# A change to a kernel

A Trainium2 kernel in raw Bass. Each change is traced through the code before it is run; then its result is given, and at the end why.

## The inputs

From the reference program:

~~~python
D_MODEL = 1024
BATCH = 1
SEQ = 512
DEPTH = 1
ATTN_WIDTH = D_MODEL // 2
ATTN_HEAD_DIM = 64
ATTN_QK_DIM = ATTN_HEAD_DIM // 2
ATTN_HEADS = ATTN_WIDTH // ATTN_HEAD_DIM
POOL_WIDTH = D_MODEL // 4
POOL_WINDOWS = (2, 4, 8, 16)
POOL_GROUPS = len(POOL_WINDOWS)
POOL_GROUP_DIM = POOL_WIDTH // POOL_GROUPS
CONV_WIDTH = D_MODEL // 4
CONV_GROUPS = 4
CONV_K = 3
MIX_WIDTH = ATTN_WIDTH + POOL_WIDTH + CONV_WIDTH
IN_WIDTH = 3 * ATTN_WIDTH + POOL_WIDTH + 3 * CONV_WIDTH
D_FF = ((8 * D_MODEL // 3 + 255) // 256) * 256
Q_BLOCK = 128
EPS = 1e-6
HEAD_DIM = 64
NA_HEADS = 8
NB_HEADS = 8
NB_KV_HEADS = 2
GRID_W = 64
NA_KH_MAX = 8
NA_KW = 16
WIN = 128
BLOCK = 128
ROPE_THETA = 10000.0
D_FF_2 = 2816
WIDTH_A = NA_HEADS * HEAD_DIM
WIDTH_BQ = NB_HEADS * HEAD_DIM
WIDTH_BKV = NB_KV_HEADS * HEAD_DIM
D_IN = 3 * WIDTH_A + WIDTH_BQ + 2 * WIDTH_BKV + 2 * D_MODEL
_drawn_inputs = setup_inputs
def setup_inputs(seed=0):
    out = dict(first_inputs(seed))
    for name, value in second_inputs(seed + 1).items():
        if name != "x":
            out[name + "_2"] = value
    return out
def setup_inputs(seed=0):
    import zlib
    import numpy as np
    out = dict(_drawn_inputs(seed))
    spreads = {}
    factors = {'lambda_q1': 8.0,
     'lambda_k1': 8.0,
     'lambda_q2': 5.505,
     'lambda_k2': 8.0,
     'ffn1_norm_2': 6.576,
     'mix_norm_2': 8.0,
     'na_rpb_2': 8.0,
     'sink_logit_2': 8.0,
     'ffn2_norm_2': 19.583,
     'final_norm_2': 7.539}
    for name, (base, spread) in spreads.items():
        noise = np.random.default_rng([zlib.crc32(name.encode()), seed]).standard_normal(out[name].shape)
        drawn = base * np.exp(spread * noise) if base else spread * noise
        out[name] = __import__('jax').numpy.asarray(drawn.astype(out[name].dtype))
    for name, factor in factors.items():
        out[name] = (out[name] * factor).astype(out[name].dtype)
    return out
~~~

## The kernel

This version passes the check below. Parts that the changes do not touch are left out, as marked.

~~~python
from contextlib import ExitStack, contextmanager
import concourse.bass as bass
import numpy as np
from concourse import mybir
P = 128
T = 512
D = 1024
KD = D // P
TT = T // P
FF = 2816
KF = FF // P
HALF = KF // 2
H = 8
DQ1 = 32
DH = 64
GRID = 64
# ... lines 17 to 37 left out
SH1, SC1, GT1, SH2, SC2, GT2 = (KD * j for j in range(6))
# ... lines 39 to 50 left out
    key = np.arange(GRID)[None, :]
# ... lines 52 to 67 left out
        self.n, self.i, self.slope = 0, None, 0
# ... lines 69 to 72 left out
def repeat(eng, times, slopes):
    before = [(c, c.n, s) for c, s in slopes]
    with eng.Fori(0, times) as i:
        for c, _, s in before:
            c.i, c.slope = i, s
        yield i
    for c, n, s in before:
        assert c.n - n == s, (c.n - n, s)
        c.n, c.i = n + s * times, None
def program(nc, ins, out):
    ctx = ExitStack()
    with ctx:
# ... lines 85 to 108 left out
        h_hi = place("h_hi", [P, KD, T], F32R)
# ... lines 110 to 132 left out
        rs = place("rs", [P, T])
# ... lines 134 to 149 left out
        (x_scaled, h_full), _ = region(OVER + 3 * T * BYTES, BIG, [(n, [P, 2, T], F32) for n in ("x_scaled", "h_full")])
# ... lines 151 to 155 left out
        (q1, k1, v1_hi, v1_lo, wt_hi, wt_lo, o1, p1, alibi, dist), at1 = region(BIG, BIG_END, [
            ("q1", [P, 4, T], F32), ("k1", [P, 4, T], F32), ("v1_hi", [P, TT, T], F32R),
            ("v1_lo", [P, TT, T], F32R), ("wt_hi", [P, 2, TT, 2 * P], F32R),
            ("wt_lo", [P, 2, TT, 2 * P], F32R), ("o1", [P, 4, T], F32), ("p1", [P, 3, 2, T], F32),
            ("alibi", [P, 2, 2 * T - P], F32), ("dist", [P, 2 * T - P], F32)])
        y_side = place("y_side", [P, 4, T], F32, at1)
# ... lines 162 to 168 left out
        (cos_sb, sin_sb, band, near_mask, yb_lo, kb), BIG2 = region(OVER, BIG, [
            ("cos_sb", [P, T], F32), ("sin_sb", [P, T], F32),
            ("band", [P, 3 * P], F32), ("near_mask", [P, GRID], F32), ("yb_lo", [P, 4, T], F32R),
            ("kb", [P, T], F32)])
        (qa, ka, va_hi, va_lo, qb, vb_hi, vb_lo, near, wt2_hi, wt2_lo, za, p2), _ = region(BIG2, END, [
            ("qa", [P, 4, T], F32), ("ka", [P, 4, T], F32), ("va_hi", [P, TT, T], F32R),
            ("va_lo", [P, TT, T], F32R), ("qb", [P, 4, T], F32), ("vb_hi", [P, TT, P], F32R),
            ("vb_lo", [P, TT, P], F32R), ("near", [P, 2, DR - 1, GRID], F32),
            ("wt2_hi", [P, 2, TT, 2 * P], F32R), ("wt2_lo", [P, 2, TT, 2 * P], F32R),
            ("za", [P, KD, T], F32), ("p2", [P, 3, T], F32)])
        size4 = 4 * T * BYTES
        ya_hi = place("ya_hi", [P, 4, T], F32R, BIG2)
        ya_lo = place("ya_lo", [P, 4, T], F32R, BIG2 + size4)
        m_hi = place("m_hi", [P, KD, T], F32R, BIG2 + 2 * size4)
        yb_hi = place("yb_hi", [P, 4, T], F32R, BIG2 + 4 * size4)
        WT_AT = BIG2 + 5 * size4 + 2 * TT * P * BYTES + 2 * (DR - 1) * GRID * BYTES
        m_lo = place("m_lo", [P, KD, T], F32R, WT_AT)
        (t_sa, t_sb, t_m), _ = region(WT_AT + 2 * size4 + KD * T * BYTES, END, [
            (n, [P, T], F32) for n in ("t_sa", "t_sb", "t_m")])
        o_tok = place("o_tok", [P, TT, D], at=BIG)
        psum = ctx.enter_context(nc.psum_tensor("psum", [P, 8, T], F32))
# ... lines 190 to 192 left out
        S_OUT1 = 20
        S_GU = [28, 88, 198]
        S_DN = [72, 132, 242]
        S_PROJ2, S_QB, S_MIX2 = 148, 154, 158
        S_MERGE, S_OUT2 = 174, 190
        N_SLABS = 258
        MOD_STEP = {8: SH2 // KD, 20: SC2 // KD}
        UN1, UN2 = 32, 64
# ... lines 201 to 220 left out
        w_high, w_ready, w_used = sem("w_high"), sem("w_ready"), sem("w_used")
        filled = [sem(f"bank_filled{b}") for b in range(8)]
        emptied = [sem(f"bank_emptied{b}") for b in range(8)]
# ... lines 224 to 226 left out
        h_high, h_whole, h_ready = sem("h_high"), sem("h_whole"), sem("h_ready")
        v_high = sem("v_high")
        alibi_set, expd, combined, wt_high = sem("alibi_set"), sem("expd"), sem("combined"), sem("wt_high")
# ... lines 230 to 233 left out
        scaled_x = sem("scaled_x")
# ... lines 235 to 237 left out
        roped, y2_high = sem("roped"), sem("y2_high")
        expd2, combined2, wt2_high, near_set = sem("expd2"), sem("combined2"), sem("wt2_high"), sem("near_set")
        sa_set, sb_set, merged, m_high, m_ready = sem("sa_set"), sem("sb_set"), sem("merged"), sem("m_high"), sem("m_ready")
        o_final, tok_set = sem("o_final"), [sem("tok_set0"), sem("tok_set1")]
        scored2, branch_set, t_set = sem("scored2"), sem("branch_set"), sem("t_set")
# ... lines 243 to 246 left out
        GEN = {"proj1": 0, "y": 1, "ffn0": 2, "ffn1": 3, "mix2": 4, "ffn2": 5}
        bank, before, full, free_at = {}, {}, {}, {}
        last_turn, n_full, n_free = {}, [0] * 8, [0] * 8
        def plan(name, b, complete=None, read=None):
            if complete is None:
                n_full[b] += 1
                complete = (filled[b], n_full[b])
            if read is None:
                n_free[b] += 1
                read = (emptied[b], n_free[b])
            bank[name], before[name], full[name], free_at[name] = b, last_turn.get(b), complete, read
            last_turn[b] = name
        def plan_slab(name, b, s, read=None):
# ... lines 260 to 281 left out
        for s_ in range(S_MIX1, S_OUT1):
            plan_slab(("slab", s_), 7, s_)
        plan(("pool", 0), 0)
        plan(("pool", 1), 1)
        plan("sub_sum", 7)
        for c in range(4):
# ... lines 288 to 294 stand in the diff
                plan(("scale", name), 7, read=(scale_set, nth))
        def plan_ffn(f):
# ... lines 297 to 300 left out
            if f == 0:
                plan(("mod", GT2 // KD), 7)
            for n in range(KD):
                plan_slab(("down", f, n), 2 + n % 2, S_DN[f] + 2 * n + 1,
# ... lines 305 to 317 stand in the diff
        for c in range(4):
            plan_slab(("qb", c), 7 if c % 2 == 0 else 5, S_QB + c, (roped, 3 + 2 * c))
            plan(("qb_turn", c), 4 if c % 2 == 0 else 6)
        for u in range(UN2):
            plan(("s2", u), u % 3, read=None if u < UN2 // 2 else (scored2, u + 1))
# ... lines 323 to 325 left out
        for s_ in range(S_MIX2, S_MERGE):
            plan_slab(("slab", s_), 3 if s_ % 2 else 7, s_)
        for n in range(KD):
            plan_slab(("gb", n), 0, S_MERGE + 2 * n, (sb_set, n + 1))
            plan(("a", n), 1, read=(branch_set, 2 * n + 1))
# ... lines 331 to 337 stand in the diff
            for half in range(2):
                plan(("fin", i, half), 2 * i + half)
        def along(value, n, i=None, step=1):
            v = value(n)
            return v if i is None else i * (value(n + step) - v) + v
        def slot_of(n, i=None, step=1):
            return bass.ds(n if i is None else i * step + n, 1)
        N_CONSTS = 7
        YS = [6, 7, 4, 5, 0, 1, 2, 3]
        KINDS1 = [("q", 1), ("k", 1), ("u", 0), ("u", 1), ("q", 2), ("k", 2), ("cg", 0), ("cg", 1),
                  ("q", 3), ("k", 3), ("xc", 0), ("xc", 1), ("bg", 0), ("bg", 1)]
        def unit2(u):
            windowed, v = u < UN2 // 2, u % (UN2 // 2)
            c, j, i = v // 8, v % 8 // 4, v % 4
            if windowed:
                return True, c, j, i, c + 4 * j, list(range(max(0, i - 1), min(TT, i + 2)))
            return False, c, j, i, 2 * c + j, list(range(TT))
        def exps2(u):
            return 2 * (u + 1) if u < UN2 // 2 else UN2 + u + 1 - UN2 // 2
        def wait_filled(eng, name, n=None, i=None, step=1):
            key = name if n is None else (*name, n)
            s_, v = full[key]
            if i is not None:
                v = along(lambda m: full[(*name, m)][1], n, i, step)
            eng.wait_ge(s_, v)
            return bank[key]
        def wait_emptied(eng, name):
            eng.wait_ge(*free_at[name])
        block = ctx.enter_context(nc.Block())
        @block.tensor
        def _(pe):
            def bank_of(name):
                return bank[name]
            def take(name, n=None, i=None, step=1):
                key = name if n is None else (*name, n)
                if i is not None:
                    key = (*name, n)
                    assert before[key] == (*name, n - step)
                    pe.wait_ge(free_at[key][0], along(lambda m: free_at[(*name, m)][1], n - step, i, step))
                elif before[key] is not None:
                    pe.wait_ge(*free_at[before[key]])
                return bank[key]
# ... lines 380 to 385 left out
            def await_slab(s, i=None, step=1):
                pe.wait_ge(w_ready, s + 1 if i is None else i * step + s + 1)
            def chunk(o, s, js, xs, ready=None, start=True, stop=True):
                last = None
                for n, (j, (b_hi, b_lo)) in enumerate(zip(js, xs)):
                    if ready is not None:
                        pe.wait_ge(ready[0], ready[1] + n + 1)
                    w = tile(s, j)
                    last = three(o, *w, b_hi, b_lo, start and n == 0, stop and n == len(js) - 1)
                return last
            hs = [(h_hi[:, k, :], h_lo[:, k, :]) for k in range(KD)]
# ... lines 397 to 430 left out
            def mod_columns(j):
                pe.wait_ge(consts_set, N_CONSTS)
                pe.wait_ge(mod_summed, j - 1)
                b = take(("mod", j))
                for n in range(KD):
                    last = pe.matmul(psum[:, b, n:n + 1], mod_acc[:, P * n:P * n + P], one_col, start=True, stop=True)
                last.then_inc(filled[b], 1)
            for s in range(S_V, S_V + 4):
                await_slab(s)
                for i in range(TT):
                    b = take(("v1", i)) if s == S_V else i
                    for j in range(2):
                        k = 2 * (s - S_V) + j
                        pe.wait_ge(h_ready, k + 1)
                        ts = slice(P * i, P * i + P)
                        ws = slice(T * j, T * j + T)
                        last = three(psum[:, b, :], h_hi[:, k, ts], h_lo[:, k, ts], w_hi[:, s % 2, ws],
                                     w_lo[:, s % 2, ws], k == 0, k == KD - 1)
                last.then_inc(w_used, 1)
            def whole(name, s, xs=hs, ready=None):
                await_slab(s)
# ... lines 452 to 460 stand in the diff
                    await_slab(s)
                    take(("slab", s))
                b = bank_of(("slab", s))
                last = chunk(psum[:, b, :], s, range(n * q, n * q + n), hs[n * q:n * q + n], None, q == 0, q == parts - 1)
                if q == parts - 1:
                    last.then_inc(w_used, 1)
            for t in range(UN1 + 4):
                if t < UN1:
                    h, i = t // 4, t % 4
                    c = h // 2
                    if t % 8 == 0:
                        wait_emptied(pe, ("slab", S_Q0 if c == 0 else S_MIX1 + 4 * (c - 1)))
# ... lines 473 to 500 left out
                if t in MOD_STEP:
                    mod_columns(MOD_STEP[t])
                if t == UN1:
                    pe.wait_ge(wpool_set, 1)
                    pe.wait_ge(pooled, 2)
                    for c2, src in enumerate((pool_d, pool_t)):
# ... lines 507 to 512 stand in the diff
                pe.wait_ge(o_squared, c + 1)
                for i in range(TT):
# ... lines 515 to 518 left out
            for c in range(4):
                b = take(("sub", c))
                for i in range(TT):
                    for j in range(2):
                        at = 8 * i + 2 * c + j
# ... lines 524 to 540 stand in the diff
                for m in range(kinds):
                    for i in range(TT):
                        last = pe.matmul(psum[:, b, 4 * m + i:4 * m + i + 1], acc[:, m, P * i:P * i + P], mean_d,
                                         start=True, stop=True)
                last.then_inc(filled[b], 1)
            def spread(key, col, ready):
                pe.wait_ge(cols_set, ready)
# ... lines 548 to 554 left out
            def ffn(f, between):
                s0 = S_GU[f]
                h0 = 8 * GEN[f"ffn{f}"]
                def pair(n, i=None):
                    for key, sl in (("gate", 0), ("up", 1)):
                        await_slab(s0 + 2 * n + sl, i, 2)
                        b = take((key, f), n, i)
                        chunk(psum[:, b, :], s0 + sl, range(KD), hs, (h_ready, h0)).then_inc(w_used, 1)
                        if n == 0 and sl == 0:
                            between()
# ... lines 565 to 676 left out
            def gates(n, i=None):
                await_slab(S_MERGE + 2 * n, i, 2)
                b = take(("gb",), n, i)
                chunk(psum[:, b, :], S_MERGE, range(KD), hs).then_inc(w_used, 1)
                await_slab(S_MERGE + 2 * n + 1, i, 2)
                b = take(("a",), n, i)
                chunk(psum[:, b, :], S_MERGE + 1, range(0, 4), ab[0]).then_inc(filled[b], 1)
                b = take(("b",), n, i)
                chunk(psum[:, b, :], S_MERGE + 1, range(4, 8), ab[1]).then_inc(w_used, 1)
# ... lines 686 to 786 left out
        def _(act):
# ... lines 788 to 798 left out
            def split_high(s, i=None, step=1):
                act.wait_ge(raw_landed[s % 2], along(lambda m: landed_at[m], s, i, step))
                if s >= 2:
                    act.wait_ge(w_used, s - 1 if i is None else i * step + s - 1)
                n = tiles_of(s) * P
                act.activation(w_hi[:, s % 2, 0:n], w_raw[:, s % 2, 0:n], ACT.Identity).then_inc(w_high, 1)
# ... lines 805 to 815 left out
            def keep_shift(j):
                b = wait_filled(act, ("shift", j))
                act.activation(mod_row[0:1, T * j:T * j + T], psum[0:1, b, :], ACT.Identity).then_inc(emptied[b], 1)
            keep_shift(0)
            for k in range(KD):
                b = wait_filled(act, ("xn", k))
                act.activation(xn_t[:, k, :], psum[:, b, :], ACT.Identity).then_inc(emptied[b], 1)
# ... lines 823 to 826 left out
            act.dma_start(dist[:, :], ins["k_dist"]).then_inc(dist_landed, 16)
            for k in range(KD):
# ... lines 829 to 836 stand in the diff
                        wait_emptied(act, ("s1", 4 * (h - 2) + 3, m))
                else:
                    act.wait_ge(dist_landed, 16)
# ... lines 840 to 846 stand in the diff
                act.activation(v1_hi[:, i, :], psum[:, b, :], ACT.Identity).then_inc(v_high, 1)
            def keep_q1(name, c):
                b = wait_filled(act, name)
                act.activation(q1[:, c, :], psum[:, b, :], ACT.Copy, scale=-float(DQ1) ** -0.5).then_inc(emptied[b], 1)
            def keep_k1(name, c):
                b = wait_filled(act, name)
                act.activation(k1[:, c, :], psum[:, b, :], ACT.Copy).then_inc(emptied[b], 1)
# ... lines 854 to 857 left out
            for t in range(UN1 + 5):
# ... lines 859 to 886 left out
                if t >= 6 and t % 2 == 0:
# ... lines 888 to 891 left out
                    act.activation(o1[r:r + DH, h // 2, 2 * P * a:2 * P * a + 2 * P], psum[r:r + DH, b, 0:2 * P], ACT.Copy)\
                       .then_inc(emptied[b], 1)
                if t < UN1:
                    if t % 4 == 0 and t // 4 + 1 < H:
                        alibi_table(t // 4 + 1)
                    for m in range(2):
                        wait_emptied(act, ("s1", t, m))
                        act.activation(p1[:, t % 3, m, :], p1[:, t % 3, m, :], ACT.Exp, bias=stat[:, t % 3, m:m + 1],
                                       scale=-1.0, accum_out=stat[:, t % 3, 2 + m:3 + m]).then_inc(expd, 1)
                if t == UN1:
                    act.wait_ge(w_used, S_OUT1)
                    for c in range(2):
                        wait_emptied(act, ("slab", S_MIX1 + KINDS1.index(("bg", c))))
                    for c in (2, 3):
                        act.activation(h_hi[:, 4 + c, :], y_side[:, c, :], ACT.Identity).then_inc(h_high, 1)
            for c in range(2):
# ... lines 908 to 919 stand in the diff
                act.wait_ge(y_set, c + 1)
                act.activation(h_hi[:, c, :], k1[:, c, :], ACT.Identity).then_inc(h_high, 1)
            def wait_summed(phase, n, i, kinds=1):
                v = SUM0 + SQUARES[phase] + kinds * (n - 1)
                act.wait_ge(summed, v if i is None else i * 2 * kinds + v)
            def square(n, i, m=0, scale=1.0):
                act.activation(sq[:, n % 2, m, :], x[:, slot_of(n, i, 2), :], ACT.Square, scale=scale).then_inc(squared, 1)
            def col_of(name, n, i, step):
                return vcol[:, slot_of(ROW_OF[name] + n, i, step)]
            def wait_new(phase, n, i, step):
                v = NEW_X[phase] + n + 1
                act.wait_ge(x_new, v if i is None else i * step + v)
            def next_h(n, i, step, col):
                act.activation(h_hi[:, slot_of(n, i, step), :], x[:, slot_of(n, i, step), :], ACT.Identity, scale=col)\
                   .then_inc(h_high, 1)
            def out_chunks(phase, s0, col=None):
                with repeat(act, KD // 2, []) as i:
                    for n in range(2):
                        wait_summed(phase, n, i)
                        split_high(s0 + n + 1, i, 2)
                        wait_new(phase, n, i, 2)
                        if col is not None:
                            next_h(n, i, 2, col_of(col, n, i, 2))
                        square(n, i)
            out_chunks("out1", S_OUT1)
            def root(name):
                b = wait_filled(act, ("sum", name))
                act.activation(rcol[:, 0:4], psum[:, b, 0:4], ACT.Sqrt, bias=eps).then_inc(emptied[b], 1)
            root("ffn0")
            act.wait_ge(mod_set, 2)
            for k in range(KD):
                act.wait_ge(scaled_x, k + 1)
                if k >= 2:
                    act.wait_ge(h_ready, 8 * GEN["ffn0"] + k - 1)
                for dst, done_ in ((h_full[:, k % 2, :], h_whole), (h_hi[:, k, :], h_high)):
                    act.activation(dst, x_scaled[:, k % 2, :], ACT.Identity, bias=modc[:, SH2 + k:SH2 + k + 1],
                                   scale=scale2[:, k:k + 1]).then_inc(done_, 1)
            def ffn(f, between, down, last=False):
                s0 = S_GU[f]
                def pair(n, i=None):
                    split_high(s0 + 2 * n + 1, i, 2)
                    if n == 0:
                        between()
                    if f == 0:
                        b = wait_filled(act, ("gate", f), n, i)
                        act.activation(t_silu[:, :], psum[:, b, :], ACT.Silu).then_inc(gate_act, 1)
                    else:
                        v = KF * (f - 1) + n + 1
                        act.wait_ge(gate_scaled, v if i is None else i + v)
                        act.activation(t_silu[:, :], t_gate[:, :], ACT.Silu).then_inc(gate_act, 1)
                    split_high(s0 + 2 * n + 2, i, 2)
                    v = KF * f + n + 1
                    act.wait_ge(hid_set, v if i is None else i + v)
                    act.activation(hid_hi[:, slot_of(n, i), :], t_hid[:, :], ACT.Identity).then_inc(hid_high, 1)
# ... lines 974 to 1020 left out
            for t in range(UN2 + 5):
# ... lines 1022 to 1024 left out
                if 0 <= u < UN2:
                    g, kts = u // 2, unit2(u)[5]
# ... lines 1027 to 1032 left out
                if t >= 6 and t % 2 == 0:
                    g = (t - 6) // 2
                    windowed, c, j = unit2(2 * g)[0:3]
                    r, a = DH * j, g % 2
                    y_ = yb_hi if windowed else ya_hi
                    b = wait_filled(act, ("o2", g))
                    act.activation(y_[r:r + DH, c, 2 * P * a:2 * P * a + 2 * P], psum[r:r + DH, b, 0:2 * P], ACT.Copy)\
                       .then_inc(y2_high, 1)
                if t < UN2:
                    windowed, _, _, _, head, kts = unit2(t)
                    w = P * len(kts)
                    act.wait_ge(scored2, t + 1)
                    act.activation(p2[:, t % 3, 0:w], p2[:, t % 3, 0:w], ACT.Exp, bias=stat[:, t % 3, 0:1],
                                   scale=-1.0, accum_out=stat[:, t % 3, 2:3]).then_inc(expd2, 1)
# ... lines 1047 to 1060 stand in the diff
                square(n, i)
                act.activation(o_scaled[:, slot_of(n, i, 2), :], x[:, slot_of(n, i, 2), :], ACT.Identity,
                               scale=col_of("final_norm_2", n, i, 2)).then_inc(o_final, 1)
            ffn(2, lambda: root("ffn2"), down2, last=True)
# ... lines 1065 to 1071 left out
        def _(dve):
# ... lines 1073 to 1091 left out
            def lambda_and_gains():
# ... lines 1093 to 1100 left out
                s0 = ROW_OF["g_subln"]
# ... lines 1102 to 1116 left out
            def mod_group(j, n):
                b = wait_filled(dve, ("mod", j))
                dve.tensor_tensor(modc[:, KD * j:KD * j + n], psum[:, b, 0:n], vcol[:, KD * j:KD * j + n], ALU.add)\
                   .then_inc(emptied[b], 1)
                wait_emptied(dve, ("mod", j))
# ... lines 1122 to 1126 left out
            def split_low(s, i=None, step=1):
                dve.wait_ge(w_high, s + 1 if i is None else i * step + s + 1)
                n = tiles_of(s) * P
                dve.tensor_tensor(w_lo[:, s % 2, 0:n], w_raw[:, s % 2, 0:n], w_hi[:, s % 2, 0:n].bitcast(F32),
                                  ALU.subtract).then_inc(w_ready, 1)
            def low(dst, whole_, high, n, i=None, step=1):
                dve.wait_ge(h_high, n + 1 if i is None else i * step + n + 1)
                dve.tensor_tensor(dst, whole_, high.bitcast(F32), ALU.subtract).then_inc(h_ready, 1)
            dve.wait_ge(mod_set, 1)
            for k in range(KD):
                m = k % 2
                wait_emptied(dve, ("xn", k))
# ... lines 1139 to 1156 stand in the diff
                if t - 1 in MOD_STEP and MOD_STEP[t - 1] == SC2 // KD:
                    mod_scale(scale2, SC2, "g_ffn")
                if t < 2 * N_MIX1 and t % 2 == 0:
                    split_low(S_MIX1 + t // 2 + 1)
                if 2 <= t <= 2 * N_MIX1 and t % 2 == 0:
                    j = t // 2 - 1
                    kind, c = KINDS1[j]
                    if kind == "xc":
                        wait_emptied(dve, ("slab", S_MIX1 + KINDS1.index(("cg", c))))
                        dve.wait_ge(pads_set, 1)
                        b = wait_filled(dve, ("slab", S_MIX1 + j))
                        dve.tensor_tensor(conv_u[:, c, 1:T + 1], psum[:, b, :], conv_c[:, c, :], ALU.mult)\
                           .then_inc(emptied[b], 1)
                    elif kind == "bg":
                        dve.wait_ge(conved, c + 1)
# ... lines 1172 to 1184 stand in the diff
                        dve.wait_ge(alibi_set, h + 1)
                    if t >= 3:
                        wait_filled(dve, ("t1", t - 3))
                    for m in range(2):
                        b = wait_filled(dve, ("s1", t, m))
                        dve.tensor_tensor_reduce(p1[:, t % 3, m, :], psum[:, b, :],
                                                 alibi[:, h % 2, T - P - P * i:2 * T - P - P * i], 1.0, 3e38,
                                                 ALU.add, ALU.min, stat[:, t % 3, m:m + 1]).then_inc(emptied[b], 1)
                u = t - 1
                if 0 <= u < UN1:
# ... lines 1195 to 1197 left out
                        dve.wait_ge(lam_set, 4)
                    done(dve.reciprocal(st[:, 4:6], st[:, 2:4]))
# ... lines 1200 to 1205 stand in the diff
            for c in range(2):
                low(h_lo[:, 4 + c, :], y_side[:, c, :], h_hi[:, 4 + c, :], 10 + c)
            wait_emptied(dve, "sub_sum")
            dve.reciprocal(rsub[:, :], rsub[:, :]).then_inc(sub_scaled, 1)
            wait_emptied(dve, ("o1", UN1 // 2 - 1))
# ... lines 1211 to 1218 left out
            def wait_new(phase, n, i, step):
                v = NEW_X[phase] + n + 1
                dve.wait_ge(x_new, v if i is None else i * step + v)
            def add_gated(name, phase, n, i, gt):
# ... lines 1223 to 1226 left out
                wait_new(phase, n, i, 2)
            def next_low(phase, gen, n, i, col):
                at = slot_of(n, i, 2)
                v = 8 * gen + n + 1
                dve.wait_ge(h_high, v if i is None else i * 2 + v)
                dve.scalar_tensor_tensor(out=h_lo[:, at, :], in0=x[:, at, :], scalar=col, in1=h_hi[:, at, :].bitcast(F32),
                                         op0=ALU.mult, op1=ALU.subtract).then_inc(h_ready, 1)
            with repeat(dve, KD // 2, []) as i:
                for n in range(2):
                    split_low(S_OUT1 + n + 1, i, 2)
                    add_gated(("out1",), "out1", n, i, GT1)
            def token_scale(name):
                wait_emptied(dve, ("sum", name))
                dve.reciprocal(rcol[:, 4:8], rcol[:, 0:4]).then_inc(cols_set, 1)
            def take_scale(name):
                b = wait_filled(dve, ("scale", name))
                dve.tensor_copy(rs[:, :], psum[:, b, :]).then_inc(scale_set, 1)
# ... lines 1244 to 1256 stand in the diff
                    low(h_lo[:, j, :], h_full[:, j % 2, :], h_hi[:, j, :], 8 * GEN["ffn0"] + j)
            def ffn(f, between, before_down, down, last=False):
                s0 = S_GU[f]
                def pair(n, i=None):
                    split_low(s0 + 2 * n + 1, i, 2)
                    if n == 0:
                        between()
                    if f:
                        b = wait_filled(dve, ("gate", f), n, i)
                        dve.tensor_tensor(t_gate[:, :], psum[:, b, :], rs[:, :], ALU.mult).then_inc(gate_scaled, 1)
                    split_low(s0 + 2 * n + 2, i, 2)
                    v = KF * f + n + 1
                    dve.wait_ge(gate_act, v if i is None else i + v)
                    b = wait_filled(dve, ("up", f), n, i)
                    dve.tensor_tensor(t_hid[:, :], psum[:, b, :], t_silu[:, :], ALU.mult).then_inc(hid_set, 1)
                    dve.wait_ge(hid_set, v if i is None else i + v)
                    dve.wait_ge(hid_high, v if i is None else i + v)
                    at = slot_of(n, i)
                    dve.tensor_tensor(hid_lo[:, at, :], t_hid[:, :], hid_hi[:, at, :].bitcast(F32), ALU.subtract)\
                       .then_inc(hid_ready, 1)
# ... lines 1277 to 1356 left out
            dve.tensor_tensor(kb[:, :], psum[:, b, :], rs[:, :], ALU.mult).then_inc(roped, 1)
            dve.wait_ge(roped, 1)
            for c in range(4):
# ... lines 1360 to 1365 left out
                dve.scalar_tensor_tensor(out=qb[:, c, :], in0=psum[:, b, :], scalar=-float(DH) ** -0.5, in1=rs[:, :],
                                         op0=ALU.mult, op1=ALU.mult).then_inc(roped, 1)
# ... lines 1368 to 1400 stand in the diff
                    if t >= 3:
                        wait_filled(dve, ("t2", t - 3))
                    b = wait_filled(dve, ("s2", t))
                    if windowed:
# ... lines 1405 to 1418 left out
                if 0 <= u < UN2:
                    windowed, w, st = unit2(u)[0], P * len(unit2(u)[5]), stat[:, u % 3, :]
                    dve.wait_ge(expd2, exps2(u))
                    if windowed:
                        done(dve.tensor_tensor(st[:, 2:3], st[:, 2:3], st[:, 6:7], ALU.add))
# ... lines 1424 to 1446 stand in the diff
                    b = wait_filled(dve, ("out2",), n, i, 2)
                    at = slot_of(n, i, 2)
# ... lines 1449 to 1603 left out
~~~

## The check

Each version is built for the chip and then run in the instruction-level simulator with its race detector on. The run must end, and the outputs must be finite and agree with the reference within bounds. A version can fail by a data race, a semaphore race, a deadlock, NaN or inf, wrong values, a read of memory that it has not written, or a refusal by the build. The simulator fills memory that was never written with NaN and refuses most reads of bytes that still belong to an earlier tile.

## Change 1, to the kernel above

~~~diff
--- before.py
+++ after.py
@@ -288,7 +288,9 @@
             plan(("sub", c), c, read=(y_set, c + 1))
         def plan_scale(name, nth, two=False):
             plan(("sum", name), 6)
-            if two:
+            if name == "ffn0":
+                plan(("scale", name), 7, read=(scaled_x, KD))
+            elif two:
                 plan(("scale", name), 7)
                 plan(("scale2", name), 6, read=(scale_set, nth))
             else:
@@ -305,13 +307,13 @@
                           (t_set, KD * (f - 1) + n + 1) if f else (x_new, NEW_X["down0"] + n + 1))
         for n in range(KD):
             plan_slab(("out1", n), 4 + n % 2, S_OUT1 + n, (x_new, NEW_X["out1"] + n + 1))
-        plan_scale("ffn0", 1)
+        plan_scale("ffn0", 0)
         plan_ffn(0)
-        plan_scale("ffn1", 2, two=True)
+        plan_scale("ffn1", 1, two=True)
         plan_ffn(1)
         for i in range(TT):
             plan_slab(("va", i), i, S_PROJ2 + 3)
-        plan_scale("mix2", 3)
+        plan_scale("mix2", 2)
         plan_slab("vb", 4, S_PROJ2 + 4)
         plan_slab("kb", 5, S_PROJ2 + 5, (roped, 1))
         plan("kb_turn", 6)
@@ -331,7 +333,7 @@
             plan_slab(("b", n), 2, S_MERGE + 2 * n + 1, (branch_set, 2 * n + 2))
         for n in range(KD):
             plan_slab(("out2", n), 4 + n % 2, S_OUT2 + n, (x_new, NEW_X["out2"] + n + 1))
-        plan_scale("ffn2", 4)
+        plan_scale("ffn2", 3)
         plan_ffn(2)
         plan(("sum", "last"), 6)
         for i in range(TT):
@@ -452,9 +454,9 @@
                 b = take(name)
                 last = chunk(psum[:, b, :], s, range(KD), xs, ready)
                 last.then_inc(w_used, 1)
-            mod_columns(GT1 // KD)
             whole(("slab", S_Q0), S_Q0)
             whole(("slab", S_Q0 + 1), S_Q0 + 1)
+            mod_columns(GT1 // KD)
             def part(s, q, parts):
                 n = KD // parts
                 if q == 0:
@@ -507,6 +509,10 @@
                         b = take(("pool", c2))
                         pe.matmul(psum[:, b, :], wpool_bd[:, c2, :], src[:, :], start=True, stop=True)\
                           .then_inc(filled[b], 1)
+            for n in range(2):
+                await_slab(S_OUT1 + n)
+                b = take(("out1", n))
+                chunk(psum[:, b, :], S_OUT1 + n, YS[0:4], [hs[k] for k in YS[0:4]], (h_ready, 8 * GEN["y"]), stop=False)
             b = take("sub_sum")
             pe.wait_ge(consts_set, N_CONSTS)
             for c in range(4):
@@ -524,17 +530,21 @@
                         last = pe.matmul(psum[DH * j:DH * j + DH, b, P * i:P * i + P],
                                          rsub[:, at:at + 1].to_broadcast([P, DH]), ident[:, :], start=True, stop=True)
                 last.then_inc(filled[b], 1)
-            ys = YS
             def out_proj(key, s0, xs, js, ready):
                 def two(n0, i=None):
                     for n in (n0, n0 + 1):
                         await_slab(s0 + n, i, 2)
                         b = take((key,), n, i, 2)
                         chunk(psum[:, b, :], s0 + n, js, xs, ready).then_inc(w_used, 1)
-                two(0)
+                if key == "out1":
+                    for n in range(2):
+                        chunk(psum[:, bank_of((key, n)), :], s0 + n, js[4:], xs[4:], (ready[0], ready[1] + 4),
+                              start=False).then_inc(w_used, 1)
+                else:
+                    two(0)
                 with repeat(pe, KD // 2 - 1, []) as i:
                     two(2, i)
-            out_proj("out1", S_OUT1, [hs[k] for k in ys], ys, (h_ready, 8 * GEN["y"]))
+            out_proj("out1", S_OUT1, [hs[k] for k in YS], YS, (h_ready, 8 * GEN["y"]))
             def token_sums(name, phase, kinds=1):
                 pe.wait_ge(summed, SUM0 + SQUARES[phase] + KD * kinds)
                 b = take(("sum", name))
@@ -829,8 +839,8 @@
                 wait_emptied(act, ("xn", k))
                 act.activation(h_hi[:, k, :], xn_t[:, k, :], ACT.Identity, bias=modc[:, SH1 + k:SH1 + k + 1],
                                scale=scale1[:, k:k + 1]).then_inc(h_high, 1)
-                if k == 0:
-                    split_high(0)
+                if k in (0, 2):
+                    split_high(k // 2)
             def alibi_table(h):
                 if h >= 2:
                     for m in range(2):
@@ -840,7 +850,7 @@
                 act.activation(alibi[:, h % 2, :], dist[:, :], ACT.Copy, scale=2.0 ** (-8.0 * (h + 1) / H))\
                    .then_inc(alibi_set, 1)
             alibi_table(0)
-            for s in range(1, 5):
+            for s in range(2, 5):
                 split_high(s)
             for i in range(TT):
                 b = wait_filled(act, ("v1", i))
@@ -908,12 +918,12 @@
                 b = wait_filled(act, ("pool", c))
                 p0 = ROW_OF["pool_scale"] + c
                 act.activation(y_side[:, c, :], psum[:, b, :], ACT.Copy, scale=vcol[:, p0:p0 + 1]).then_inc(emptied[b], 1)
+            for c in range(2):
+                wait_emptied(act, ("pool", c))
+                act.activation(h_hi[:, 4 + c, :], y_side[:, c, :], ACT.Identity).then_inc(h_high, 1)
             wait_emptied(act, ("o1", UN1 // 2 - 1))
             for c in range(4):
                 act.activation(q1[:, c, :], o1[:, c, :], ACT.Square).then_inc(o_squared, 1)
-            for c in range(2):
-                wait_emptied(act, ("pool", c))
-                act.activation(h_hi[:, 4 + c, :], y_side[:, c, :], ACT.Identity).then_inc(h_high, 1)
             b = wait_filled(act, "sub_sum")
             act.activation(rsub[:, :], psum[:, b, 0:32], ACT.Sqrt, bias=eps).then_inc(emptied[b], 1)
             for c in range(4):
@@ -1047,14 +1057,19 @@
                     if windowed:
                         act.activation(stat[:, t % 3, 6:7], stat[:, t % 3, 0:1], ACT.Exp, bias=sink[:, head:head + 1])\
                            .then_inc(expd2, 1)
-            with repeat(act, KD, []) as i:
-                split_high(S_MERGE + 1, i, 2)
-                act.wait_ge(sb_set, i + 1)
+            def gates(n, i=None):
+                act.wait_ge(sb_set, n + 1 if i is None else i + 1)
                 act.activation(t_sb[:, :], t_sb[:, :], ACT.Sigmoid).then_inc(sa_set, 1)
-                act.activation(t_sa[:, :], za[:, bass.ds(i, 1), :], ACT.Sigmoid).then_inc(sa_set, 1)
-                split_high(S_MERGE + 2, i, 2)
-                act.wait_ge(merged, i + 1)
-                act.activation(m_hi[:, bass.ds(i, 1), :], t_m[:, :], ACT.Identity).then_inc(m_high, 1)
+                act.activation(t_sa[:, :], za[:, slot_of(n, i), :], ACT.Sigmoid).then_inc(sa_set, 1)
+                split_high(S_MERGE + 2 * n + 2, i, 2)
+                if n < KD - 1:
+                    split_high(S_MERGE + 2 * n + 3, i, 2)
+                act.wait_ge(merged, n + 1 if i is None else i + 1)
+                act.activation(m_hi[:, slot_of(n, i), :], t_m[:, :], ACT.Identity).then_inc(m_high, 1)
+            split_high(S_MERGE + 1)
+            with repeat(act, KD - 1, []) as i:
+                gates(0, i)
+            gates(KD - 1)
             out_chunks("out2", S_OUT2, "ffn2_norm_2")
             def down2(n, i):
                 wait_new("down2", n, i, 2)
@@ -1139,18 +1154,18 @@
                 done(dve.tensor_scalar(hm[:, m, :], xn_t[:, k, :], scale1[:, k:k + 1], modc[:, SH1 + k:SH1 + k + 1],
                                        ALU.mult, ALU.add))
                 low(h_lo[:, k, :], hm[:, m, :], h_hi[:, k, :], k)
-                if k == 0:
-                    split_low(0)
-            for s in range(1, 5):
+                if k in (0, 2):
+                    split_low(k // 2)
+            for s in range(2, 5):
                 split_low(s)
             for i in range(TT):
                 b = bank[("v1", i)]
                 dve.wait_ge(v_high, i + 1)
                 dve.tensor_tensor(v1_lo[:, i, :], psum[:, b, :], v1_hi[:, i, :].bitcast(F32), ALU.subtract)\
                    .then_inc(emptied[b], 1)
-            mod_group(GT1 // KD, KD)
             split_low(5)
             split_low(6)
+            mod_group(GT1 // KD, KD)
             for t in range(UN1 + 5):
                 if t - 1 in MOD_STEP:
                     mod_group(MOD_STEP[t - 1], KD)
@@ -1172,13 +1187,6 @@
                         b = wait_filled(dve, ("slab", S_MIX1 + j))
                         dve.tensor_tensor(y_side[:, 2 + c, :], psum[:, b, :], conv_c[:, c, :], ALU.mult)\
                            .then_inc(emptied[b], 1)
-                u = t - 3
-                if 0 <= u < UN1:
-                    b = bank[("t1", u)]
-                    at = slice(P * (u % 2), P * (u % 2) + P)
-                    dve.wait_ge(wt_high, u + 1)
-                    dve.tensor_tensor(wt_lo[:, u // 2 % 2, :, at], psum[:, b, :].rearrange("p (k q) -> p k q", k=TT),
-                                      wt_hi[:, u // 2 % 2, :, at].bitcast(F32), ALU.subtract).then_inc(emptied[b], 1)
                 if t < UN1:
                     h, i = t // 4, t % 4
                     if i == 0:
@@ -1200,6 +1208,13 @@
                     done(dve.tensor_scalar(p1[:, n, 1, :], p1[:, n, 1, :], st[:, 5:6], neg_lam, ALU.mult, ALU.mult))
                     dve.scalar_tensor_tensor(out=p1[:, n, 0, :], in0=p1[:, n, 0, :], scalar=st[:, 4:5],
                                              in1=p1[:, n, 1, :], op0=ALU.mult, op1=ALU.add).then_inc(combined, 1)
+                u = t - 3
+                if 0 <= u < UN1:
+                    b = bank[("t1", u)]
+                    at = slice(P * (u % 2), P * (u % 2) + P)
+                    dve.wait_ge(wt_high, u + 1)
+                    dve.tensor_tensor(wt_lo[:, u // 2 % 2, :, at], psum[:, b, :].rearrange("p (k q) -> p k q", k=TT),
+                                      wt_hi[:, u // 2 % 2, :, at].bitcast(F32), ALU.subtract).then_inc(emptied[b], 1)
                 if t == UN1:
                     for n, c in enumerate((2, 3)):
                         low(h_lo[:, 4 + c, :], y_side[:, c, :], h_hi[:, 4 + c, :], 8 + n)
@@ -1244,13 +1259,13 @@
                 dve.wait_ge(*free_at[("scale", name)])
                 done(dve.tensor_scalar(rs_half[:, :], rs[:, :], 0.5, None, ALU.mult))
             token_scale("ffn0")
-            take_scale("ffn0")
+            b = wait_filled(dve, ("scale", "ffn0"))
             dve.wait_ge(mod_set, 2)
             for k in range(KD + 1):
                 if k < KD:
                     if k >= 2:
                         dve.wait_ge(h_high, 8 * GEN["ffn0"] + k - 1)
-                    dve.tensor_tensor(x_scaled[:, k % 2, :], x[:, k, :], rs[:, :], ALU.mult).then_inc(scaled_x, 1)
+                    dve.tensor_tensor(x_scaled[:, k % 2, :], x[:, k, :], psum[:, b, :], ALU.mult).then_inc(scaled_x, 1)
                 if k:
                     j = k - 1
                     dve.wait_ge(h_whole, j + 1)
@@ -1368,33 +1383,6 @@
                 dve.wait_ge(roped, 3 + 2 * c)
             embed(("qb_turn", 3), qb[:, 3, :])
             for t in range(UN2 + 5):
-                if 6 <= t <= UN2 + 2 and t % 4 == 2:
-                    j = t // 4 - 1
-                    b = wait_filled(dve, ("slab", S_MIX2 + j))
-                    if j < 8 and j % 2 == 0:
-                        dve.scalar_tensor_tensor(out=qa[:, j // 2, :], in0=psum[:, b, :], scalar=-float(DH) ** -0.5,
-                                                 in1=rs[:, :], op0=ALU.mult, op1=ALU.mult).then_inc(emptied[b], 1)
-                    else:
-                        dst = ka[:, j // 2, :] if j < 8 else za[:, j - 8, :]
-                        dve.tensor_tensor(dst, psum[:, b, :], rs[:, :], ALU.mult).then_inc(emptied[b], 1)
-                u = t - 3
-                if 0 <= u < UN2:
-                    kts = unit2(u)[5]
-                    b = bank[("t2", u)]
-                    at = (slice(None), u // 2 % 2, slice(kts[0], kts[-1] + 1), slice(P * (u % 2), P * (u % 2) + P))
-                    dve.wait_ge(wt2_high, u + 1)
-                    dve.tensor_tensor(wt2_lo[at], psum[:, b, 0:P * len(kts)].rearrange("p (k q) -> p k q", q=P),
-                                      wt2_hi[at].bitcast(F32), ALU.subtract).then_inc(emptied[b], 1)
-                if t >= 6 and t % 2 == 0:
-                    g = (t - 6) // 2
-                    windowed, c, j = unit2(2 * g)[0:3]
-                    r, a = DH * j, g % 2
-                    y_, yl = (yb_hi, yb_lo) if windowed else (ya_hi, ya_lo)
-                    at = (slice(r, r + DH), c, slice(2 * P * a, 2 * P * a + 2 * P))
-                    b = bank[("o2", g)]
-                    dve.wait_ge(y2_high, g + 1)
-                    dve.tensor_tensor(yl[at], psum[r:r + DH, b, 0:2 * P], y_[at].bitcast(F32), ALU.subtract)\
-                       .then_inc(emptied[b], 1)
                 if t < UN2:
                     windowed, c, j, i, head, kts = unit2(t)
                     w, st = P * len(kts), stat[:, t % 3, :]
@@ -1424,23 +1412,57 @@
                     done(dve.reciprocal(st[:, 4:5], st[:, 2:3]))
                     dve.tensor_scalar(p2[:, u % 3, 0:w], p2[:, u % 3, 0:w], st[:, 4:5], None, ALU.mult)\
                        .then_inc(combined2, 1)
+                if 6 <= t <= UN2 + 2 and t % 4 == 2:
+                    j = t // 4 - 1
+                    b = wait_filled(dve, ("slab", S_MIX2 + j))
+                    if j < 8 and j % 2 == 0:
+                        dve.scalar_tensor_tensor(out=qa[:, j // 2, :], in0=psum[:, b, :], scalar=-float(DH) ** -0.5,
+                                                 in1=rs[:, :], op0=ALU.mult, op1=ALU.mult).then_inc(emptied[b], 1)
+                    else:
+                        dst = ka[:, j // 2, :] if j < 8 else za[:, j - 8, :]
+                        dve.tensor_tensor(dst, psum[:, b, :], rs[:, :], ALU.mult).then_inc(emptied[b], 1)
+                u = t - 3
+                if 0 <= u < UN2:
+                    kts = unit2(u)[5]
+                    b = bank[("t2", u)]
+                    at = (slice(None), u // 2 % 2, slice(kts[0], kts[-1] + 1), slice(P * (u % 2), P * (u % 2) + P))
+                    dve.wait_ge(wt2_high, u + 1)
+                    dve.tensor_tensor(wt2_lo[at], psum[:, b, 0:P * len(kts)].rearrange("p (k q) -> p k q", q=P),
+                                      wt2_hi[at].bitcast(F32), ALU.subtract).then_inc(emptied[b], 1)
+                if t >= 6 and t % 2 == 0:
+                    g = (t - 6) // 2
+                    windowed, c, j = unit2(2 * g)[0:3]
+                    r, a = DH * j, g % 2
+                    y_, yl = (yb_hi, yb_lo) if windowed else (ya_hi, ya_lo)
+                    at = (slice(r, r + DH), c, slice(2 * P * a, 2 * P * a + 2 * P))
+                    b = bank[("o2", g)]
+                    dve.wait_ge(y2_high, g + 1)
+                    dve.tensor_tensor(yl[at], psum[r:r + DH, b, 0:2 * P], y_[at].bitcast(F32), ALU.subtract)\
+                       .then_inc(emptied[b], 1)
                 if t < UN2 and t % 4 == 1:
                     split_low(S_MIX2 + t // 4 + 1)
-            with repeat(dve, KD, []) as i:
-                split_low(S_MERGE + 1, i, 2)
-                b = wait_filled(dve, ("gb",), 0, i)
+            def merge(n, i=None):
+                def at(slope, v):
+                    return v if i is None else i * slope + v
+                b = wait_filled(dve, ("gb",), n, i)
                 dve.tensor_tensor(t_sb[:, :], psum[:, b, :], rs[:, :], ALU.mult).then_inc(sb_set, 1)
-                split_low(S_MERGE + 2, i, 2)
-                dve.wait_ge(sa_set, i * 2 + 2)
+                split_low(S_MERGE + 2 * n + 2, i, 2)
+                dve.wait_ge(sa_set, at(2, 2 * n + 2))
                 for key, t_ in (("a", t_sa), ("b", t_sb)):
-                    b = wait_filled(dve, (key,), 0, i)
+                    b = wait_filled(dve, (key,), n, i)
                     dve.tensor_tensor(t_[:, :], psum[:, b, :], t_[:, :], ALU.mult).then_inc(branch_set, 1)
-                dve.wait_ge(branch_set, i * 2 + 2)
+                dve.wait_ge(branch_set, at(2, 2 * n + 2))
                 dve.tensor_tensor(t_m[:, :], t_sa[:, :], t_sb[:, :], ALU.add).then_inc(merged, 1)
-                dve.wait_ge(merged, i + 1)
-                dve.wait_ge(m_high, i + 1)
-                dve.tensor_tensor(m_lo[:, bass.ds(i, 1), :], t_m[:, :], m_hi[:, bass.ds(i, 1), :].bitcast(F32),
+                if n < KD - 1:
+                    split_low(S_MERGE + 2 * n + 3, i, 2)
+                dve.wait_ge(merged, at(1, n + 1))
+                dve.wait_ge(m_high, at(1, n + 1))
+                dve.tensor_tensor(m_lo[:, slot_of(n, i), :], t_m[:, :], m_hi[:, slot_of(n, i), :].bitcast(F32),
                                   ALU.subtract).then_inc(m_ready, 1)
+            split_low(S_MERGE + 1)
+            with repeat(dve, KD - 1, []) as i:
+                merge(0, i)
+            merge(KD - 1)
             with repeat(dve, KD // 2, []) as i:
                 for n in range(2):
                     split_low(S_OUT2 + n + 1, i, 2)
~~~

### Trace

1. The hunks, in order.
- `plan_scale`: "ffn0" now sits on bank 7 with `read=(scaled_x, KD)`. The `nth` values for `scale_set` become 0, 1, 2, 3.
- PE: `mod_columns(GT1 // KD)` moves after the two Q0 slabs.
- PE: a new loop before `sub_sum` takes ("out1", 0) and ("out1", 1) on banks 4 and 5, with `await_slab(S_OUT1 + n)`, and runs the first four K chunks. `out_proj` finishes them with `js[4:]`.
- ACT: `split_high(1)` moves into the k loop at k = 2. The pool halves' `h_hi` writes move ahead of the o1 squares.
- ACT: the merge loop becomes `gates`, seven trips plus one.
- DVE: `split_low(1)` moves likewise, and `mod_group(GT1)` goes after splits 5 and 6. The `wt_lo` block moves later in the t loop.
- DVE: `x_scaled` reads PSUM bank 7 instead of `rs`.
- DVE: the second attention loop's three evacuation blocks move later. The merge loop becomes `merge`, seven trips plus one.

2. ffn0 scale. Does bank 7 get reused while DVE still reads it? The reads end with `.then_inc(scaled_x, 1)`, eight times. The next turn of bank 7 is ("mod", GT2 // KD), whose `take` waits on `scaled_x >= 8`. `tensor_tensor` here has one PSUM input (bank 7) and one SBUF input (`x`), which is legal by the Trainium skill's PSUM page: VectorE may take at most one tensor input from PSUM. `scale_set` loses one increment, and the planned values drop by one each (ffn1 1, mix2 2, ffn2 3), so they agree. In `ffn(0)` the printed `pair` reads `rs` only under `if f:`. The code of ffn1's two scales is left out.

3. `mod_columns(GT1)` after slabs S_Q0 and S_Q0+1. With 14 entries in `KINDS1`, and `range(S_MIX1, S_OUT1)` ending at S_OUT1 = 20, S_MIX1 = 6, so the Q0 slabs are 4 and 5. PE slab 4 needs `w_ready >= 5`, and slab 5 needs 6. DVE now does split 5, then 6. Split 6 needs `w_high >= 7`, hence ACT's `w_used >= 5`, given by slab 4. DVE then waits for mod, which PE issues after slab 5. This closes on the split chain. The bank plan of ("mod", GT1 // KD) is left out, so its order against the slabs' banks cannot be settled.

4. `split_high(1)` at k = 2. It fills slot 1 of `w_hi` for the first time, and `if s >= 2` skips the `w_used` wait. `split_low(1)` waits `w_high >= 2`. The order stays 0, 1, 2, 3, 4 on both engines. Closed.

5. `wt_lo` later in the DVE loop. At trip t, DVE needs s1(t) and then `expd` of t-1 before it empties t1(t-3). Could PE withhold s1(t) until t1(t-3) is emptied? The printed part of PE's trip begins with the `if t < UN1` branch; the transposes are in left-out lines. ACT's `exp` of trip t-1 does not depend on DVE's trip t. No printed line makes a cycle. In the last trips (t = 32, 33, 34) there is no s1, and units 29, 30, 31 are emptied in turn.

6. The new out1 prologue. PE does:
`for n in range(2): await_slab(S_OUT1 + n)`, with `pe.wait_ge(w_ready, s + 1 ...)`.
So n = 0 waits `w_ready >= 21`, and n = 1 waits `w_ready >= 22`. How many `split_low` calls has DVE made by then? Slabs 0 and 1 in the k loop; 2, 3, 4 in `range(2, 5)`; 5 and 6 singly. That is 7. In the t loop, `if t < 2 * N_MIX1 and t % 2 == 0: split_low(S_MIX1 + t // 2 + 1)`: t = 0 gives slab 7, t = 12 gives 13, t = 26 gives 20. These are 14 more, so `w_ready` = 21 and n = 0 can pass.

7. `chunk` for n = 0 waits `h_ready` 9, 10, 11, 12. The values 9 and 10 are DVE's `low(..., 8 + n)` at t = 32. The values 11 and 12 are `low(..., 10 + c)` after the loop, fed by ACT's `h_high` for the pool halves. ACT now makes those before the o1 squares and after the pool banks, which PE filled at t = UN1. The suspicion of a cycle through `h_ready` closes: none of these waits needs `sub_sum`.

8. Which line splits slab 21? On DVE the next `split_low` is in
`with repeat(dve, KD // 2, []) as i: ... split_low(S_OUT1 + n + 1, i, 2)`,
whose first trip (i = 0, n = 0) is slab 21, since S_OUT1 + 1 = 21. Ahead of it on the same queue stands
`wait_emptied(dve, "sub_sum")`.
That wait needs ACT's `activation(rsub[:, :], psum[:, b, 0:32], ACT.Sqrt, ...)`, which follows `wait_filled(act, "sub_sum")`. The bank is filled by PE after `b = take("sub_sum")`, now below the prologue.

9. Could a left-out line split slab 21 earlier? `split_low(s)` waits `w_high >= s + 1` and gives one `w_ready`, with each slab split once. The repeat's first trip is slab 21 itself, so an earlier split would count it twice and shift every later `w_ready`. ACT agrees: `out_chunks("out1", S_OUT1)` has `split_high(s0 + n + 1, i, 2)`, first slab 21, after ACT's own `wait_filled(act, "sub_sum")`. The left-out DVE lines 1211 to 1218 also come after the `sub_sum` wait.

10. The cycle, then. PE sits at `await_slab(21)` with `w_ready` = 21, needing 22. DVE sits at `wait_emptied(dve, "sub_sum")`. ACT squares o1, then sits at `wait_filled(act, "sub_sum")`. PE's `sub_sum` matmuls are behind its own wait. In the old order PE did `sub_sum` and `sub` first and met `await_slab(21)` only inside `two(0)`. There slab 21 could be split while PE worked through slab 20.

11. Does `out_proj` keep its counts? It would resume with `ready[1] + 4`, thus `h_ready` 13 to 16, and `start=False` on the same banks 4 and 5. The increments on `w_used` stay one per slab. This is sound but is not reached.

12. Merge. ACT splits 175, then 176 + 2i and 177 + 2i for i = 0 to 6 (ending at 189), then 190. DVE's order is the same. `split_high(177)` waits `w_used >= 176`, given by slab 175's `b` matmuls, which do not wait for this trip's `merged`. `t_m` is overwritten only after DVE's own `m_high` wait. No fault shows.

13. Second attention loop. The evacuations at trip t now follow s2(t) and the normalisation of t-1. The waits moved with their blocks (`wt2_high`, `y2_high`, slab filled). PE's trip is left out; no printed line closes a cycle.

14. Weighing. The bank plan of the mod turn and the PE trip orders stay unproved, but nothing printed fails there. The wait for `w_ready >= 22` ahead of `sub_sum` cannot be met on any schedule. The forecast is that PE, ACT and DVE block each other shortly after the first attention loop.

Verdict before the run: it deadlocks (chance of passing: 3 in 100).

### Result

The version deadlocked.

~~~text
DeadlockException: Deadlock detected!
simulate(): machine quiescent with 12 timeline(s) still parked — deadlock:
  Core 0: ACT waits for PE, PE waits for DVE, DVE waits for ACT.
  The program has branches, so an instruction said to be still to come may never run.
  Core 0: ACT is stuck at I-6412 (Activation, kernel.py:928): bank_filled7 (Sem132) is 2 and must be >= 3. PE I-1479 (Matmult, kernel.py:521) would add 1, but comes 29 instructions after I-1442, where PE is stuck; 6 more instructions would add to it.
  Core 0: PE is stuck at I-1442 (EventSemaphore, just before kernel.py:383): w_ready (Sem123) is 21 and must be >= 22. DVE I-8318 (TensorTensor, kernel.py:1145) would add 1, but comes 17 instructions after I-8286, where DVE is stuck; 74 more instructions would add to it.
  Core 0: DVE is stuck at I-8286 (Reci
~~~

## Trying a fix

Step 10 found it: PE needs `w_ready` 22 ahead of `sub_sum`, DVE holds slab 21's split behind `sub_sum`, and ACT waits for `bank_filled7` 3. The repair limits the prologue to slab 20, already split, leaving the repeats' split order untouched.

~~~diff
--- before.py
+++ after.py
@@ -510,8 +510,7 @@
                         pe.matmul(psum[:, b, :], wpool_bd[:, c2, :], src[:, :], start=True, stop=True)\
                           .then_inc(filled[b], 1)
-            for n in range(2):
-                await_slab(S_OUT1 + n)
-                b = take(("out1", n))
-                chunk(psum[:, b, :], S_OUT1 + n, YS[0:4], [hs[k] for k in YS[0:4]], (h_ready, 8 * GEN["y"]), stop=False)
+            await_slab(S_OUT1)
+            b = take(("out1", 0))
+            chunk(psum[:, b, :], S_OUT1, YS[0:4], [hs[k] for k in YS[0:4]], (h_ready, 8 * GEN["y"]), stop=False)
             b = take("sub_sum")
             pe.wait_ge(consts_set, N_CONSTS)
@@ -538,7 +537,9 @@
                         chunk(psum[:, b, :], s0 + n, js, xs, ready).then_inc(w_used, 1)
                 if key == "out1":
-                    for n in range(2):
-                        chunk(psum[:, bank_of((key, n)), :], s0 + n, js[4:], xs[4:], (ready[0], ready[1] + 4),
-                              start=False).then_inc(w_used, 1)
+                    chunk(psum[:, bank_of((key, 0)), :], s0, js[4:], xs[4:], (ready[0], ready[1] + 4),
+                          start=False).then_inc(w_used, 1)
+                    await_slab(s0 + 1)
+                    b = take((key, 1))
+                    chunk(psum[:, b, :], s0 + 1, js, xs, ready).then_inc(w_used, 1)
                 else:
                     two(0)
~~~

PE now needs only `w_ready` 21 before `sub_sum`, so ACT and DVE can pass it and split slab 21. Slab 20 resumes on bank 4 with `start=False`; slab 21 runs whole on bank 5, and each still gives one `w_used`. The remaining risk is a second fault that the deadlock hid: the ffn0 scale read from bank 7, the moved evacuations or the merge. Their printed counts agree, so a pass is likelier than not. Chance of passing: 83 in 100.

The patched version passed the check.

The run confirms that the ring is gone and that the rest of the change passes together with the patch; no hunk was tested alone, and the patched version was not run on a chip. The patch cures the fault. It gives up slab 21's half of the prologue, so bank 5's first four K chunks no longer precede `sub_sum`. Between DVE's `sub_sum` wait and its split of slab 21 stand the left-out lines 1211 to 1218, so that the engines get from one to the other is shown by the run and not by the printed code alone. Splitting slab 21 on ACT and DVE ahead of their `sub_sum` waits might be another repair; the repeats whose first split is slab 21 would have to change with it.

## Why change 1 failed

No wait may need an increment queued behind itself through other engines; the rule comes from the code, where each engine meets its waits in the order written. Before the change, `sub_sum` and the `sub` matmuls preceded the first `await_slab` for slab 21, which protected the splits behind the `sub_sum` waits. A chip would hang too, since the Trainium skill's page on debugging hangs names unsatisfiable semaphore waits as a cause.

The trace in hindsight. The forecast of a deadlock was right, and steps 6, 8 and 10 decided it. Step 9's argument that no left-out line splits slab 21 earlier is settled by `w_ready` at 21. Step 2's claim that ("mod", GT2 // KD) is the next turn of bank 7 rested on left-out lines of `plan_ffn`. Steps 3, 5 and 13 left bank plans and PE trip orders open. The deadlock comes after the code of steps 3 and 5, and the patched version keeps the changes of steps 2, 3, 5 and 13 and passes the check. No second fault showed.

To carry over. When work on one engine is hoisted above another result it produces, recount every semaphore the hoisted code waits on, and check that the engines raising it do not first wait, directly or through another engine, for the result now behind it.
